# A change to a kernel

A Trainium2 kernel in Tile. Each change is traced through the code before it is run; then its result is given, and at the end why.

## The inputs

From the reference program:

~~~python
D_MODEL = 1024
BATCH = 1
SEQ = 256
DEPTH = 2
D_MIX = D_MODEL
CONV_CH = D_MIX // 4
CONV_K = 31
CONV_IN = 2 * CONV_CH
MLA_NOPE = 64
MLA_ROPE = 32
MLA_V = 64
MLA_QK = MLA_NOPE + MLA_ROPE
MLA_OUT = D_MIX // 2
MLA_HEADS = MLA_OUT // MLA_V
MLA_Q_LORA = D_MODEL // 4
MLA_KV_LORA = D_MODEL // 8
MLA_IN = MLA_Q_LORA + MLA_KV_LORA + MLA_ROPE
ROPE_THETA = 10000.0
Q_BLOCK = 128
RWKV_HEAD = 64
RWKV_CH = D_MIX - CONV_CH - MLA_OUT
RWKV_HEADS = RWKV_CH // RWKV_HEAD
DECAY_LORA = 64
ICLR_LORA = 64
GATE_LORA = 128
RWKV_IN = 3 * RWKV_CH + DECAY_LORA + ICLR_LORA + GATE_LORA
IN_COLS = CONV_IN + MLA_IN + RWKV_IN
D_FF = ((8 * D_MODEL // 3 + 127) // 128) * 128
N_EXPERTS = 8
TOP_K = 2
MOE_FF = 7 * D_MODEL // 2
MOE_BLOCK = 256
N_DENSE = (DEPTH + 1) // 2
N_MOE = DEPTH // 2
N_MOD = 6
RMS_EPS = 1e-6
LN_EPS = 1e-5
RWKV_GN_EPS = 64e-5
kernel_name = 'hybrid_parallel_group_block'
~~~

The reference program's inputs, by name, type and shape:

~~~text
x: float32 [1, 256, 1024]
c: float32 [1, 1024]
positions: int32 [1, 256]
ada_w: float32 [1024, 6144]
ada_b: float32 [6144]
ada_layer_bias: float32 [2, 6144]
norm1_g: float32 [2, 1024]
norm2_g: float32 [2, 1024]
w_in: float32 [2, 1024, 1952]
w_out: float32 [2, 1024, 1024]
conv_w: float32 [2, 31, 256]
conv_b: float32 [2, 256]
conv_ln_g: float32 [2, 256]
conv_ln_b: float32 [2, 256]
mla_q_norm_g: float32 [2, 256]
mla_w_uq: float32 [2, 256, 768]
mla_kv_norm_g: float32 [2, 128]
mla_w_ukv: float32 [2, 128, 1024]
qk_norm_q: float32 [2, 96]
qk_norm_k: float32 [2, 96]
rwkv_mu: float32 [2, 1024]
rwkv_w0: float32 [2, 256]
rwkv_w_up: float32 [2, 64, 256]
rwkv_a0: float32 [2, 256]
rwkv_a_up: float32 [2, 64, 256]
rwkv_g_up: float32 [2, 128, 256]
rwkv_k_k: float32 [2, 256]
rwkv_k_a: float32 [2, 256]
rwkv_r_k: float32 [2, 4, 64]
rwkv_ln_g: float32 [2, 256]
rwkv_ln_b: float32 [2, 256]
ffn_w_gate: float32 [1, 1024, 2816]
ffn_w_up: float32 [1, 1024, 2816]
ffn_w_down: float32 [1, 2816, 1024]
moe_router: float32 [1, 1024, 8]
moe_w_gate: float32 [1, 8, 1024, 3584]
moe_w_up: float32 [1, 8, 1024, 3584]
moe_w_down: float32 [1, 8, 3584, 1024]
~~~

## The kernel

This version passes the check below. Parts that the changes do not touch are left out, as marked.

~~~python
import math
from contextlib import ExitStack
import concourse.bass as bass
import concourse.tile as tile
from concourse import mybir
from concourse._compat import with_exitstack
F32 = mybir.dt.float32
F32R = mybir.dt.float32r
BF16 = mybir.dt.bfloat16
I32 = mybir.dt.int32
AF = mybir.ActivationFunctionType
OP = mybir.AluOpType
AX = mybir.AxisListType
PSUM = bass.MemoryType.PSUM
P = 128
T = 256
D = 1024
KD = 8
L = 2
NE = 8
FF = 2816
NFF = FF // 256
MFF = 3584
NG = MFF // 512
# ... lines 25 to 34 left out
HB = 1
# ... lines 36 to 49 left out
WSPLIT = (100, 2)
OSPL = (100, 3)
E_X = (0, 0)
E_Z = (1, 1)
E_R = (1, 0)
E_N = (1, 2)
E_P = (1, 2)
E_Q = (1, 1)
E_T = (0, 0)
E_K = (0, 0)
E_A = (1, 1)
KNOBS = dict(CONV_P=(0, 4, 8, 12, 16), CONV_V=(9, 10, 11, 12, 13, 14, 15, 16), WSPLIT=(2, 3, 4, 100), OSPL=(2, 3, 4, 100), DEPTH_H=(2, 3), ADA_P=(0, 1, 2, 3, 4, 5), AH=(1, 2), LPRE=(2, 3, 4),
             E_X=(0, 1), E_Z=(0, 1), E_R=(0, 1, 2), E_N=(0, 1, 2), E_P=(0, 1, 2), E_Q=(0, 1, 2), E_T=(0, 1), E_K=(0, 1), E_A=(0, 1))
# ... lines 63 to 69 stand in the diff
        ("lb", 48), ("n1", 8), ("n2", 8), ("qn", 2), ("kvn", 1), ("gq", 1), ("gk", 1), ("gr", 64), ("mu", 8), ("a0", 2), ("kk", 2),
        ("ka", 2), ("rk", 2)]
VO, _o = {}, 0
for _n, _w in _VEC:
    VO[_n] = (_o, _w)
    _o += _w
NV = _o
_CST = [("mA", 256), ("mcum", 129), ("lev", 160), ("id32", 32), ("hones", 2), ("ifr", 16)]
CO, _o = {}, 0
for _n, _w in _CST:
    CO[_n] = (_o, _w)
    _o += _w
NC_ = _o
# ... lines 83 to 85 left out
def trunk(ctx: ExitStack, tc: tile.TileContext, A, out, dbg=None, stop=None, soff=0):
    nc = tc.nc
    V, S, G, PE = nc.vector, nc.scalar, nc.gpsimd, nc.tensor
    cst = ctx.enter_context(tc.tile_pool(name="cst", bufs=1))
    big = ctx.enter_context(tc.tile_pool(name="big", bufs=1))
    spl = ctx.enter_context(tc.tile_pool(name="spl", bufs=3))
    sm = ctx.enter_context(tc.tile_pool(name="sm", bufs=2))
    dr = ctx.enter_context(tc.tile_pool(name="dr", bufs=1, space=bass.MemoryType.DRAM))
    ring = ctx.enter_context(tc.tile_pool(name="ring", bufs=RING))
    ps = ctx.enter_context(tc.tile_pool(name="ps", bufs=1, space=PSUM))
    PB = {"mm": 2, "at": 2, "r0": 1, "r1": 1, "pt": 1, "cv": 1}
    FREE4 = ("r0", "r1", "pt", "cv")
    rot = [0]
    def bank(tag, shape, name):
        if tag is None:
            tag = FREE4[rot[0] % 4]
            rot[0] += 1
        return ps.tile(shape, F32, tag=tag, name=name, bufs=PB[tag])
# ... lines 104 to 108 left out
    def wtile(src, n):
        pool, m = rings.pop(0)
        rings.append((pool, m))
        w = pool.tile([P, 2048], F32, tag="w", name="w", bufs=m)
# ... lines 113 to 116 left out
    def drop_ring(pool):
        rings[:] = [r for r in rings if r[0] is not pool]
    def phase_pool(name):
        return tc.tile_pool(name=name, bufs=1, side="right", reuse_waits="tile")
    ccol = cst.tile([P, KD], F32, name="ccol")
    nc.scalar.dma_start(ccol, A["c"])
    x = big.tile([P, 2, D], F32, tag="x", name="x")
# ... lines 124 to 133 left out
    def load_consts():
        cs = big.tile([P, D], F32, tag="cs", name="cs")
        hold.append(cs)
# ... lines 137 to 178 left out
    for l in range(L):
# ... lines 180 to 182 left out
        G.tensor_scalar(g32[:, l], vc(l, "n1", 0, 16), math.sqrt(D), None, OP.mult)
# ... lines 184 to 186 left out
    S.activation(silu, ccol, AF.Tanh, scale=0.5)
    V.tensor_scalar(silu, silu, 0.5, 0.5, OP.mult, OP.add)
    V.tensor_tensor(cpad[:, :, 0], silu, ccol, OP.mult)
    def cond_tiles(ws, tag):
# ... lines 191 to 197 left out
        S.copy(rows[:, :n * P], pb[:, :n * P])
# ... lines 199 to 206 left out
    def ada_rest(pool, a, b):
        for j in range(a, b, 2):
            ws = []
            for i in range(2):
                w = pool.tile([P, D], F32, tag="adw", name="adw", bufs=ADA_B)
                nc.sync.dma_start(w, A["ada"][j + i])
                ws.append(w)
# ... lines 214 to 220 left out
    def gates(l, a):
        pb = bank("pt", [P, 512], "pgate")
        PE.transpose(pb[0:8, 0:P], mod[:, l, a:a + 8], ident)
        g_ = sm.tile([P, T], F32, tag="F", name="g8")[0:8, 0:P]
        S.copy(g_, pb[0:8, 0:P])
        nc.gpsimd.dma_start(grows[l][a // 24], g_)
    def gate_row(l, a, tag):
        t_ = big.tile([P, D], F32, tag=tag, name="g" + tag)
        nc.gpsimd.dma_start(t_, grows[l][a // 24].rearrange("a b -> (a b)").unsqueeze(0).to_broadcast([P, D]))
# ... lines 230 to 233 left out
    def rope_tables():
# ... lines 235 to 255 left out
        for lim, op, dd in ((math.pi, OP.is_gt, -2 * math.pi), (-math.pi, OP.is_lt, 2 * math.pi)):
# ... lines 257 to 265 left out
    def splitw(src, n=1024, shape=None, eng=None, pool=None):
        wh = (pool or spl).tile([P, 1024], F32R, tag="wh", name="wh", bufs=3 if pool in (None, spl) else MSPL)
        wl = wls[0].tile([P, 1024], F32R, tag="wl", name="wl", bufs=wls[1])
        h = wh[:, :n]
        lo = wl[:, :n]
        if shape is not None:
            h = h.rearrange("p (a b) -> p a b", a=shape[0])
            lo = lo.rearrange("p (a b) -> p a b", a=shape[0])
        S.copy(h, src)
        if eng is G and GH > 1:
            a = shape[0] if shape else n
            for i in range(GH):
                c_ = slice(i * a // GH, (i + 1) * a // GH)
# ... lines 279 to 283 left out
        PE.matmul(o, aH, bH, start=start, stop=False)
        PE.matmul(o, aH, bL, start=False, stop=False)
        PE.matmul(o, aL, bH, start=False, stop=stop)
    def squares(xn, ss, t, hf):
        c_ = slice(hf * 512, (hf + 1) * 512)
        S.activation(xn[:, t, c_], x[:, t, c_], AF.Square, accum_out=ss[:, t, hf:hf + 1])
    def norm_front(xn, ss):
        rs = sm.tile([P, 2], F32, tag="rs", name="rs")
        for t in range(2):
            V.tensor_scalar(rs[:, t:t + 1], ss[:, t, 0:1], ss[:, t, 1:2], D * RMS_EPS, OP.add, OP.add)
# ... lines 294 to 296 left out
        for kp in range(4):
            pt = bank(FREE4[kp], [P, 2, T], "pxT")
            for t in range(2):
                for kk in range(2):
                    k = 2 * kp + kk
                    PE.transpose(pt[:, kk, t * P:(t + 1) * P], xn[:, t, k * P:(k + 1) * P], ident)
            xT.append(pt)
        return xT
    def modulate(out_, in_, l, a, k, act=None):
        g, sh = mod[:, l, a + 8 + k:a + 9 + k], mod[:, l, a + k:a + k + 1]
        if k % 2 if act is None else act:
# ... lines 308 to 310 left out
    def norm_k(xT, l, a, k, hH, hL, act=None):
        F = sm.tile([P, T], F32, tag="F", name="F")
        modulate(F, xT[k // 2][:, k % 2], l, a, k, act)
        S.copy(hH[:, k], F)
        V.tensor_tensor(hL[:, k], F, hH[:, k].bitcast(F32), OP.subtract)
    def new_xn():
        return big.tile([P, 2, D], F32, tag="xn", name="xn"), sm.tile([P, 2, 2], F32, tag="ss", name="ss")
# ... lines 318 to 331 left out
    def rproj(l, xT, hH, hL, mx):
        puR = [bank(tg, [P, 2, T], "puR") for tg in ("mm", "mm", "at", "at")]
        wr = None
        if l == 0:
            w2 = mx.tile([P, 4, D], F32, tag="MT", name="w2")
        def stage(k):
            ws = []
            for j in (k, 8 + k):
# ... lines 340 to 342 left out
                elif i < 6:
                    tg = ("smA", "cs")[i - 4]
                    w = big.tile([P, D], F32, tag=tg, name=tg)
                else:
                    w = mx.tile([P, D], F32, tag="adw", name="adw", bufs=ADA_B)
                nc.sync.dma_start(w, A["ada"][j])
                ws.append(w)
            pc = cond_tiles(ws, None)
            V.tensor_tensor(mod[:, 0, k:k + 1], pc[:, 0:1], bias[:, 0, k:k + 1], OP.add)
            V.tensor_scalar(mod[:, 0, 8 + k:9 + k], pc[:, 1:2], bias[:, 0, 8 + k:9 + k], g32[:, 0, k:k + 1], OP.add, OP.mult)
            V.tensor_copy(cond[:, k:k + 1], pc[:, 0:1])
            V.tensor_copy(cond[:, 8 + k:9 + k], pc[:, 1:2])
        if l:
            for k in range(KD):
                norm_k(xT, l, 0, k, hH, hL)
            for i in range(4):
                wr = wtile(A["winR"][l, i], 2048)
                for k4 in range(2):
                    WH, WL = splitw(wr[:, k4 * D:(k4 + 1) * D], eng=G if 2 * i + k4 < LPRE else wsel(WSPLIT[l]))
                    for k in range(4 * k4, 4 * k4 + 4):
                        for h in range(2):
                            c_ = slice((k % 4) * 256 + h * P, (k % 4) * 256 + (h + 1) * P)
# ... lines 365 to 370 left out
        for i, tg in enumerate(("gate", "cB")):
            t_ = big.tile([P, 2, 2, T], F32, tag=tg, name="xS")
            for q in range(2):
                (S.copy, V.tensor_copy)[q](t_[:, q], xT[2 * i + q])
                xS.append(t_[:, q])
        stage(0)
        for k in range(KD):
# ... lines 378 to 382 left out
            WH, WL = splitw(wr[:, (k % 2) * D:(k % 2 + 1) * D])
            for i in range(8):
                o = puR[i // 2][:, i % 2]
                c_ = slice(i * P, (i + 1) * P)
# ... lines 387 to 392 left out
    def mixers(l, hH, hL, puR, mx):
# ... lines 394 to 396 left out
        def cp_(e, v=False):
            return V.tensor_copy if e[l] == 1 or e[l] == 0 and v else S.copy
        def rbank(shape, name):
            rr[0] += 1
            return bank(("r0", "r1")[rr[0] % 2], shape, name)
        def thread_r():
            smA = big.tile([P, D], F32, tag="smA", name="smA")
# ... lines 404 to 440 left out
            psS = bank("cv", [P, 512], "psS")
# ... lines 442 to 449 left out
            S.copy(rsx, rs.unsqueeze(2).to_broadcast([P, 8, 64]))
# ... lines 451 to 462 left out
            for j in range(2):
                pc = rbank([P, 2, 129], "pc")
                for c in range(2):
                    PE.matmul(pc[:, c], th1[:, c, j * P:(j + 1) * P], C("mcum"), start=True, stop=True)
                S.activation(Ep[:, j], pc, AF.Exp)
                S.activation(En[:, j], pc, AF.Exp, scale=-1.0)
# ... lines 469 to 514 left out
            psB = bank("cv", [P, 512], "psB")
# ... lines 516 to 520 left out
            S.copy(bsum, psB[:, :8])
# ... lines 522 to 540 left out
            for c in range(2):
                for h in range(4):
                    j, s = divmod(h, 2)
                    hc = c * 4 + h
                    r0 = 64 * s
                    pa = rbank([P, 4, P], "pA")
                    arhs = AR[r0:r0 + 64, j, c].rearrange("p a t -> p (a t)")
                    PE.matmul(pa[:, 0:2].rearrange("p a t -> p (a t)"), bt[r0:r0 + 64, j, c * P:(c + 1) * P], arhs, start=True, stop=True)
                    PE.matmul(pa[:, 2:4].rearrange("p a t -> p (a t)"), kt[r0:r0 + 64, j, c * P:(c + 1) * P], arhs, start=True, stop=True)
# ... lines 550 to 554 left out
            hss = [slice(c * 4, c * 4 + 4) for c in range(2)]
            rt = ("r0", "r1")
            q32 = [slice(32 * i, 32 * i + 32) for i in range(4)]
            NTl, Rr, Tt, Xx = [], [], [], []
            for c in range(2):
# ... lines 560 to 572 left out
                Xx.append(mx.tile([P, 4, 64], F32, tag=f"X{c}", name="X")[:, :, 0:32])
# ... lines 574 to 639 left out
            pS = bank("r0", [P, 2, 64], "pS")
            for h in range(4):
                j, s = divmod(h, 2)
                r = slice(64 * s, 64 * s + 64)
                PE.matmul(pS[r, j], bktok[:, 1, h * 64:(h + 1) * 64], vtok[:, 0, h * 64:(h + 1) * 64], start=True, stop=False)
                PE.matmul(pS[r, j], bktok[:, 0, h * 64:(h + 1) * 64], WU[0][:, 1, h], start=False, stop=True)
            for j in range(2):
                for s in range(2):
                    r = slice(64 * s, 64 * s + 64)
# ... lines 649 to 657 left out
            for c in range(2):
# ... lines 659 to 669 left out
                V.tensor_reduce(st[:, 0:4], py, AX.X, OP.add)
# ... lines 671 to 675 left out
                V.tensor_reduce(st[:, 4:8], ysq, AX.X, OP.add)
# ... lines 677 to 684 left out
        def thread_m():
# ... lines 686 to 696 left out
            pst = bank("pt", [P, 512], "pst")
# ... lines 698 to 714 left out
            S.copy(krT[0:32], pu[0:32, 1])
            kr0 = mx.tile([P, 2, 32], F32, tag="kr0", name="kr0")
            pst = bank("pt", [P, 512], "pst")
            for t in range(2):
                PE.transpose(pst[:, 32 + 32 * t:64 + 32 * t], krT[0:32, t * P:(t + 1) * P], ident[0:32, 0:32])
            S.copy(kr0, pst[:, 32:96].rearrange("p (t d) -> p t d", t=2))
# ... lines 721 to 735 left out
            r1 = r12[:, 0]
# ... lines 737 to 745 left out
            rope(krr[:, 0:1], kr0[:, 0:1], tb[:, 1, 0], 1, r1[:, 0:1], r2[:, 0:1])
            rope(krr[:, 1:2], kr0[:, 1:2], tb[:, 1, 1], 1, r1[:, 0:1], r2[:, 0:1])
# ... lines 748 to 752 left out
            for t in range(2):
                for hf in range(2):
                    pq = bank("at", [P, 512], "pq")
# ... lines 756 to 759 left out
                    pk = bank("at", [P, 512], "pk")
# ... lines 761 to 765 left out
                V.tensor_reduce(s8[:, 0, t], j1, AX.X, OP.add)
                rope(q[:, t, :, 64:96], q[:, t, :, 64:96], tb[:, 0, t], 8, r1, r2)
# ... lines 768 to 770 left out
                V.tensor_reduce(s8[:, 1, t], j2, AX.X, OP.add)
# ... lines 772 to 780 left out
            def head_a(h):
                if h % 4 == 0:
                    kf = mx.tile([P, 2, 4, 96], F32, tag="kf", name="kf")
                    qk["kf"] = kf
                    for t in range(2):
                        r_ = s8[:, 1, t, h:h + 4]
                        (G if E_K[l] else V).tensor_tensor(kf[:, t, :, 0:64], kv[:, t, h:h + 4, 0:64], r_.unsqueeze(2).to_broadcast([P, 4, 64]), OP.mult)
                        (G if E_K[l] else V).tensor_tensor(kf[:, t, :, 64:96], krr[:, t:t + 1].to_broadcast([P, 4, 32]), r_.unsqueeze(2).to_broadcast([P, 4, 32]), OP.mult)
                qkT = qkTs[h % 2]
                pt = bank("mm", [P, 2, T], "ptq")
                for i, (src, hh) in enumerate(((q, h), (qk["kf"], h % 4))):
                    for t in range(2):
                        PE.transpose(pt[:96, i, t * P:(t + 1) * P], src[:, t, hh], ident)
                S.activation(qkT[:96, 0], pt[:96, 0], AF.Copy, scale=gq[:96, l, 0:1])
                (V.tensor_scalar(qkT[:96, 1], pt[:96, 1], gq[:96, l, 1:2], None, OP.mult) if E_Q[l] == 1 or E_Q[l] == 0 and h % 2 else
                 S.activation(qkT[:96, 1], pt[:96, 1], AF.Copy, scale=gq[:96, l, 1:2]))
                psc = bank("at", [P, 512], "psc")
# ... lines 798 to 801 left out
                mxx = sm.tile([P, 4], F32, tag="mxx", name="mxx", bufs=4)
                V.tensor_reduce(mxx[:, 0:1], psc[:, 0:128], AX.X, OP.max)
                V.tensor_reduce(mxx[:, 1:2], psc[:, 128:384], AX.X, OP.max)
                V.scalar_tensor_tensor(mxx[:, 0:2], mxx[:, 0:2], -1.0, s8[:, 0, :, h], OP.mult, OP.mult)
                pe = mx.tile([P, 384], F32, tag="pe", name="pe", bufs=DEPTH_H[l])
# ... lines 807 to 810 left out
            def head_b(h, psc, pe, mxx):
                ppt = bank(("pt", "cv")[h % 2], [P, 4, P], "ppt")
# ... lines 813 to 824 left out
            for h in range(8):
                hq.append((h, *head_a(h)))
                yield
                if len(hq) == DEPTH_H[l]:
                    head_b(*hq.pop(0))
# ... lines 830 to 835 left out
        def thread_c():
# ... lines 837 to 843 left out
            S.copy(ca, pua)
# ... lines 845 to 856 left out
            pcv = bank("cv", [P, 2, T], "pcv") if npe else None
# ... lines 858 to 885 left out
            pm = bank("cv", [P, 512], "pm")
# ... lines 887 to 892 left out
            pvv = bank("cv", [P, 512], "pvv")
# ... lines 894 to 899 left out
            pm2 = bank("cv", [P, 512], "pm2")
# ... lines 901 to 913 left out
        def drive(threads):
            p0 = tc.cur_priority
            live = [[g, a, float(n), 0, p0 + b] for g, a, n, b in threads]
            while live:
# ... lines 918 to 930 left out
        S.copy(mixH[:, 0:2], yc)
        V.tensor_tensor(mixL[:, 0:2], yc, mixH[:, 0:2].bitcast(F32), OP.subtract)
        dump(f"yc{l}", yc)
        for j2 in range(2):
            pt = bank(("cv", "pt")[j2], [P, 2, T], "ptm")
            for jj in range(2):
                for t in range(2):
                    PE.transpose(pt[:, jj, t * P:(t + 1) * P], ot[:, t, (2 * j2 + jj) * P:(2 * j2 + jj + 1) * P], ident)
            S.copy(mixH[:, 2 + 2 * j2:4 + 2 * j2], pt)
            V.tensor_tensor(mixL[:, 2 + 2 * j2:4 + 2 * j2], pt, mixH[:, 2 + 2 * j2:4 + 2 * j2].bitcast(F32), OP.subtract)
        for c in range(2):
            pt = bank(("r0", "r1")[c], [P, 2, P], "ptr")
            c_ = slice(c * P, (c + 1) * P)
            for j in range(2):
                PE.transpose(pt[:, j], yt[:, c, j * P:(j + 1) * P], ident)
            S.copy(mixH[:, 6:8, c_], pt)
            V.tensor_tensor(mixL[:, 6:8, c_], pt, mixH[:, 6:8, c_].bitcast(F32), OP.subtract)
        return mixH, mixL
    def gated_add(acc, gb, sq, ts=(0, 1)):
        xn, ss = sq
        for t in ts:
            for hf in range(2):
                cs_ = slice(hf * 512, (hf + 1) * 512)
                tmp = xn[:, t, cs_]
                V.tensor_tensor(tmp, acc[t][hf], gb[:, cs_], OP.mult)
                V.tensor_tensor(x[:, t, cs_], x[:, t, cs_], tmp, OP.add)
                squares(xn, ss, t, hf)
    def accs():
        return [[bank(tg, [P, 512], "acc") for _ in range(2)] for tg in ("mm", "at")]
    def outproj(l, mixH, mixL, gb, sq):
# ... lines 961 to 963 left out
        def mm(k, t, WH, WL):
            ts_ = slice(t * P, (t + 1) * P)
            for hf in range(2):
                cs_ = slice(hf * 512, (hf + 1) * 512)
                mm3(acc[t][hf], mixH[:, k, ts_], mixL[:, k, ts_], WH[:, cs_], WL[:, cs_], k == 0, k == KD - 1)
        last = []
        for k in range(KD):
            if k % 2 == 0:
                w = wt[k // 2]
            W = splitw(w[:, (k % 2) * D:(k % 2 + 1) * D], eng=wsel(OSPL[l]))
# ... lines 974 to 976 left out
            else:
                last.append(W)
        for t in range(2):
            for i in range(3):
                mm(5 + i, t, *last[i])
            gated_add(acc, gb, sq, (t,))
    def dense_ffn(hH, hL, fp, sq):
        acc = accs()
        pend = None
        def down(p, last, ts=(0, 1), W=None):
            f, H, Lo, wd, kk = p
            WH, WL = W or splitw(wd[:, kk * D:(kk + 1) * D])
            for t in ts:
                ts_ = slice(t * P, (t + 1) * P)
                for hf in range(2):
                    cs_ = slice(hf * 512, (hf + 1) * 512)
                    mm3(acc[t][hf], H[:, ts_], Lo[:, ts_], WH[:, cs_], WL[:, cs_], f == 0, last)
        for i in range(NFF):
# ... lines 995 to 997 left out
            if i == NFF - 3:
                gates(0, 40)
                gb = gate_row(0, 40, "smA")
# ... lines 1001 to 1004 left out
            for kk in range(2):
# ... lines 1006 to 1011 left out
                sgt = fp.tile([P, T], F32, tag="sgt", name="sgt", bufs=2)
                S.activation(sgt, pgu[:, 0], AF.Silu)
                V.tensor_tensor(sgt, sgt, pgu[:, 1], OP.mult)
                H = fp.tile([P, T], F32R, tag="h1H", name="h1H", bufs=2)
                Lo = fp.tile([P, T], F32R, tag="h1L", name="h1L", bufs=2)
                S.copy(H, sgt)
                V.tensor_tensor(Lo, sgt, H.bitcast(F32), OP.subtract)
                if pend is not None and f < 2 * NFF - 1:
                    down(pend, False)
                    pend = None
                pend = [pend, (f, H, Lo, wd, kk)] if pend else (f, H, Lo, wd, kk)
        W = [splitw(p[3][:, p[4] * D:(p[4] + 1) * D]) for p in pend]
        for t in range(2):
            for i in range(2):
                down(pend[i], i == 1, (t,), W[i])
            gated_add(acc, gb, sq, (t,))
    rg = cst.tile([P, KD, NE], F32, name="rg")
    shr = cst.tile([P, NE], F32, name="shr")
    def router_gain():
        V.tensor_tensor(rg, router, mod[:, 1, 24:32].unsqueeze(2).to_broadcast([P, KD, NE]), OP.mult)
        V.tensor_reduce(shr, rg.rearrange("p k e -> p e k"), AX.X, OP.add)
        pb = bank("pt", [P, 512], "pshr")
# ... lines 1034 to 1036 left out
    def logits(xn, ss):
        xF = big.tile([P, 2, KD, P], F32, tag="hH", name="xF")
        pl = bank("mm", [P, 512], "pl")
        for t in range(2):
            for k4 in range(2):
                k_ = slice(4 * k4, 4 * k4 + 4)
                pt = bank(FREE4[2 * t + k4], [P, 4, P], "pxT")
                for kk in range(4):
                    k = 4 * k4 + kk
                    PE.transpose(pt[:, kk], x[:, t, k * P:(k + 1) * P], ident)
                if k4:
                    S.copy(xF[:, t, k_], pt)
                else:
                    V.tensor_copy(xF[:, t, k_], pt)
# ... lines 1051 to 1053 left out
        V.scalar_tensor_tensor(rs, ss[:, :, 0], D * RMS_EPS, ss[:, :, 1], OP.add, OP.add)
# ... lines 1055 to 1057 left out
        po = bank("at", [P, 512], "plt")
# ... lines 1059 to 1063 left out
    def moe(xn, gb, mp, pl, rs):
        mA = C("mA").rearrange("p (f t) -> p f t", f=2)
        csm = mp.tile([P, NCM], F32, tag="csm", name="csm")
        nc.scalar.dma_start(csm, A["csm"])
        iota = csm[:, 0:P]
        pr = mp.tile([P, 2, NE], F32, tag="pr", name="pr")
        lm = mp.tile([P, 2, 2], F32, tag="lm", name="lm")
        for t in range(2):
            V.scalar_tensor_tensor(pr[:, t], pl[:, t * NE:(t + 1) * NE], rs[:, t:t + 1], shr, OP.mult, OP.add)
        V.tensor_reduce(lm[:, :, 0], pr, AX.X, OP.max)
        V.tensor_tensor(pr, pr, lm[:, :, 0:1].to_broadcast([P, 2, NE]), OP.subtract)
        S.activation(pr, pr, AF.Exp)
        dm = mp.tile([P, 1], F32, tag="dm", name="dm")
        S.activation(dm, pr[:, 0, 0:1], AF.Silu)
        a = mp.tile([P, 2, NE, NE], F32, tag="ra", name="ra")
        b = mp.tile([P, 2, NE, NE], F32, tag="rb", name="rb")
        mlo = csm[:, 128:256].rearrange("p (t e f) -> p t e f", t=2, e=NE)
        sel = mp.tile([P, 2, NE], F32, tag="sel", name="sel")
# ... lines 1082 to 1084 left out
        V.tensor_reduce(sel, a, AX.X, OP.add)
        V.tensor_scalar(sel, sel, 1.5, None, OP.is_lt)
        pp = bank("cv", [P, 512], "pp")
# ... lines 1088 to 1090 left out
        slot = mp.tile([P, 2, NE], F32, tag="slot", name="slot")
        V.tensor_scalar(slot, sel, -1000.0, 1000.0 + soff, OP.mult, OP.add)
        V.tensor_tensor(slot, slot, pp[:, 0:2 * NE].rearrange("p (t e) -> p t e", t=2), OP.add)
        dump("slot", slot)
        wgt = mp.tile([P, 2, NE], F32, tag="wgt", name="wgt")
        V.tensor_tensor(wgt, pr, sel, OP.mult)
        V.tensor_reduce(lm[:, :, 1], wgt, AX.X, OP.add)
        V.reciprocal(lm[:, :, 1], lm[:, :, 1])
        V.tensor_tensor(wgt, wgt, lm[:, :, 1:2].to_broadcast([P, 2, NE]), OP.mult)
        dump("wgt", wgt)
        npre = len(rings)
        pn = bank("cv", [P, 512], "pn")
        for t in range(2):
            PE.matmul(pn[:, 0:NE], ones, sel[:, t], start=(t == 0), stop=(t == 1))
        cmx = mp.tile([P, NE + 1], F32, tag="cmx", name="cmx")
        V.tensor_copy(cmx[:, 0:NE], pn[:, 0:NE])
        V.tensor_reduce(cmx[:, NE:], pn[:, 0:NE], AX.X, OP.max)
        am = mp.tile([P, 16], F32, tag="am", name="am")
        ami = mp.tile([P, 2], I32, tag="ami", name="ami")
# ... lines 1110 to 1117 stand in the diff
        which = nc.values_load(ami[0:1, 0:1], min_val=0, max_val=len(ARMS))
        tc.switch_hint({e: which for e in mybir.ALL_ENGINES}, len(ARMS) + 1, label="moe")
        x32 = [mp.tile([P, 4, P], F32, tag=f"x32{i}", name="x32") for i in range(2)]
        xHL = [(t[:, 0], t[:, 1]) for t in (big.tile([P, 2, KD, P], F32R, tag="hH", name="xHL"),)]
        xHL.append(tuple(big.tile([P, KD, P], F32R, tag=t, name=n) for t, n in (("smA", "xH"), ("gate", "xL"))))
        ohTs = [mp.tile([P, 2, P], F32R, tag=f"ohT{i}", name="ohT") for i in range(3)]
        sws = [mp.tile([P, 1], F32, tag=f"sw{i}", name="sw") for i in range(3)]
        def positions():
            sq3 = [P, NE, NE]
            a3, b3, perm = a[:, 0], a[:, 1], b[:, 0]
            rk = mp.tile([P, NE], F32, tag="rk", name="rk")
            V.tensor_scalar(cmx[:, 0:1], cmx[:, 0:1], 1000.0, None, OP.add)
            c3 = cmx[:, 0:NE]
            V.tensor_tensor(a3, c3.unsqueeze(1).to_broadcast(sq3), c3.unsqueeze(2).to_broadcast(sq3), OP.subtract)
            V.scalar_tensor_tensor(b3, a3, 0.0, mlo[:, 0], OP.is_equal, OP.mult)
            V.scalar_tensor_tensor(a3, a3, 0.0, b3, OP.is_gt, OP.add)
            V.tensor_reduce(rk, a3, AX.X, OP.add)
            V.tensor_tensor(perm, rk.unsqueeze(1).to_broadcast(sq3), csm[:, 0:NE].unsqueeze(2).to_broadcast(sq3), OP.is_equal)
            slotP = mp.tile([P, 2, NE], F32, tag="slotP", name="slotP")
            wgtP = mp.tile([P, 2, NE], F32, tag="wgtP", name="wgtP")
            co = mp.tile([P, NE], F32, tag="co", name="co")
            coi = mp.tile([P, NE], I32, tag="coi", name="coi")
            for o, i in ((co, csm[:, 0:NE]), (slotP[:, 0], slot[:, 0]), (slotP[:, 1], slot[:, 1]), (wgtP[:, 0], wgt[:, 0]), (wgtP[:, 1], wgt[:, 1])):
                V.tensor_tensor(a3, perm, i.unsqueeze(1).to_broadcast(sq3), OP.mult)
                V.tensor_reduce(o, a3, AX.X, OP.add)
# ... lines 1143 to 1157 stand in the diff
                    xt = big.tile([P, KD, P], F32, tag="hL", name="xt")
                    tmp = [xt[:, k] for k in range(KD)]
                else:
                    tmp = [x32[k // 4][:, k % 4] for k in range(KD)]
                pgs = []
            xH, xL = xHL[j % 2]
            for k4 in range(2):
                if n > 64:
                    pg = bank("cv" if r else ("r0", "r1")[k4], [P, 4, P], "pgth")
                    pgs += [pg[:, kk] for kk in range(4)]
                for k in range(4 * k4, 4 * k4 + 4):
                    for t in range(2):
                        PE.matmul(pgs[k], xn[:, t, k * P:(k + 1) * P], oh[:, t, 0:n], start=(t == 0), stop=(t == 1))
                for k in range(4 * k4, 4 * k4 + 4):
                    modulate(tmp[k], pgs[k], 1, 24, k, k4)
                if n > 64:
                    k_ = slice(4 * k4, 4 * k4 + 4)
                    src = xt[:, k_] if r else x32[k4]
# ... lines 1176 to 1187 stand in the diff
                        PE.matmul(po[r_, 256:257], w_[:, t], wgt[:, t, r:r + 1], start=(t == 0), stop=(t == 1))
                V.tensor_copy(ohTs[i], po[:, 0:256].rearrange("p (t s) -> p t s", t=2))
                V.tensor_copy(sws[i], po[:, 256:257])
            return got
        def overflow(fp):
            for e in range(NE):
                s2 = fp.tile([P, 2], F32, tag="s2", name="s2")
                oh = fp.tile([P, 2, P], F32, tag="oh2", name="oh2")
                for t in range(2):
                    V.tensor_scalar(s2[:, t:t + 1], slot[:, t, e:e + 1], -float(P), None, OP.add)
                    V.tensor_scalar(oh[:, t], iota, s2[:, t:t + 1], None, OP.is_equal)
                xg = big.tile([P, KD, P], F32, tag="hL", name="xg")
                for k in range(KD):
                    pg = bank("cv", [P, 512], "pg2")
                    for t in range(2):
                        PE.matmul(pg[:, :P], xn[:, t, k * P:(k + 1) * P], oh[:, t], start=(t == 0), stop=(t == 1))
                    modulate(xg[:, k], pg[:, :P], 1, 24, k)
                ohT = fp.tile([P, 2, P], F32, tag="ohT2", name="ohT2")
                for t in range(2):
                    V.tensor_scalar(oh[:, t], oh[:, t], wgt[:, t, e:e + 1], None, OP.mult)
                po = bank("cv", [P, 512], "po2")
                for t in range(2):
                    PE.transpose(po[:, t * P:(t + 1) * P], oh[:, t], ident)
                V.tensor_copy(ohT, po[:, 0:256].rearrange("p (t s) -> p t s", t=2))
                y = [bank(t_, [P, 512], "y2") for t_ in ("r0", "r1")]
                for g in range(NG):
                    pgu = [bank("mm", [P, 512], "pG2"), bank("at", [P, 512], "pU2")]
                    for pp_, nm in zip(pgu, ("mg", "mu")):
                        for k2 in range(4):
                            w = fp.tile([P, 1024], F32, tag="fw", name="fw", bufs=2)
# ... lines 1218 to 1221 left out
                    h1 = fp.tile([P, 512], F32, tag="h12", name="h12")
                    S.activation(h1, pgu[0], AF.Silu)
                    V.tensor_tensor(h1, h1, pgu[1], OP.mult)
                    pt = bank("cv", [P, 4, P], "pth2")
                    for i in range(4):
                        PE.transpose(pt[:, i], h1[:, i * P:(i + 1) * P], ident)
                    hT = fp.tile([P, 4, P], F32, tag="hT2", name="hT2")
                    V.tensor_copy(hT, pt)
                    for i in range(4):
                        w = fp.tile([P, 1024], F32, tag="fw", name="fw", bufs=2)
                        nc.sync.dma_start(w, A["md"][e, g, i // 2, :, (i % 2) * D:(i % 2 + 1) * D])
                        for hf in range(2):
                            PE.matmul(y[hf], hT[:, i], w[:, hf * 512:(hf + 1) * 512],
                                      start=(g == 0 and i == 0), stop=(g == NG - 1 and i == 3))
                for hf in range(2):
                    cs_ = slice(hf * 512, (hf + 1) * 512)
                    yy = fp.tile([P, 512], F32, tag="yy2", name="yy")
                    V.tensor_tensor(yy, y[hf], gb[:, cs_], OP.mult)
                    for t in range(2):
                        pc = bank("mm", [P, 512], "pc2")
                        PE.matmul(pc, ohT[:, t], yy, start=True, stop=True)
                        V.tensor_tensor(x[:, t, cs_], x[:, t, cs_], pc, OP.add)
        def order_of(e):
            o = []
            for g in range(NG):
                o += [("mg", e, g, 0), ("mu", e, g, 0), ("mg", e, g, 1), ("mu", e, g, 1)]
                if g:
                    o += [("md", e, g - 1, 0), ("md", e, g - 1, 1)]
            return o + [("md", e, NG - 1, 0), ("md", e, NG - 1, 1)]
        slots = []
        for pool, m in rings:
            slots.append(pool.tile([P, 2048], F32, tag="w", name="w", bufs=m))
        turn = [0]
        def load(key, parts=False):
            w, (nm, e, g, hf) = slots[turn[0] % npre], key
            src = A[nm][at[e], g, hf] if e else A[nm][0, g, hf]
            if e:
                src = src.rearrange("o p c -> (o p) c")
            turn[0] += 1
            if parts:
                for i in range(2):
                    nc.sync.dma_start(*(a.rearrange("p (a h c) -> p h a c", a=2, h=2)[:, i] for a in (w, src)))
            else:
                nc.sync.dma_start(w, src)
            return w
# ... lines 1267 to 1273 stand in the diff
        spare = big.tile([P, 2, 512], F32, tag="cs", name="spare")
# ... lines 1275 to 1300 stand in the diff
                assert got[0] == key[0] and got[2:] == key[1:]
                if pre:
                    key, w = pre.pop(0)
                    assert got == key
                    return w
                return load(got, j == NE - 1 and not keys)
            def gateup(g):
                h1 = spare[:, (j * NG + g) % 2]
                if small:
                    pG = bank("mm", [P, 512], "pGU")
                    for hf in range(2):
                        w = [nextw(nm, g, hf) for nm in ("mg", "mu")]
# ... lines 1313 to 1319 stand in the diff
                pG = bank("mm", [P, 512], "pG")
                pU = bank("at", [P, 512], "pU")
                for hf in range(2):
                    for pp_, nm in ((pG, "mg"), (pU, "mu")):
                        w = nextw(nm, g, hf)
                        for q2 in range(2):
                            WH, WL = msplit(w[:, q2 * 1024:(q2 + 1) * 1024])
                            for kk in range(2):
                                k = hf * 4 + q2 * 2 + kk
                                cs_ = slice(kk * 512, (kk + 1) * 512)
                                mm3(pp_, xH[:, k], xL[:, k], WH[:, cs_], WL[:, cs_], k == 0, k == KD - 1)
                S.activation(h1, pG, AF.Silu)
                V.tensor_tensor(h1, h1, pU, OP.mult)
                return h1
            ys = []
            def down(g, h1):
                wds = [nextw("md", g, hf) for hf in range(2)]
# ... lines 1337 to 1344 stand in the diff
                    if g == 0:
                        ys.append(bank(("r0", "r1")[j % 2], [P, 512], "y"))
                    for i in range(4):
                        for hf in range(2):
                            o = (i % 2) * D + hf * 512
                            PE.matmul(ys[0][64 * hf:64 * hf + 64], H[:, i], wds[i // 2][:, o:o + 512], start=g == 0 and i == 0, stop=g == NG - 1 and i == 3)
                    return
                H = mp.tile([P, 4, P], F32R, tag="mH", name="mH", bufs=HB)
                Lo = mp.tile([P, 4, P], F32R, tag="mL", name="mL", bufs=HB)
                S.copy(H, pt)
                V.tensor_tensor(Lo, pt, H.bitcast(F32), OP.subtract)
                if g == 0:
                    ys.extend(bank(t_, [P, 512], "y") for t_ in ("r0", "r1"))
                def mm(i, hf, WH, WL):
                    mm3(ys[hf], H[:, i], Lo[:, i], WH, WL, g == 0 and i == 0, g == NG - 1 and i == 3)
                last = j == NE - 1 and g == NG - 1
                for i in range(2 if last else 4):
                    WH, WL = msplit(wds[i // 2][:, (i % 2) * D:(i % 2 + 1) * D])
                    for hf in range(2):
                        cs_ = slice(hf * 512, (hf + 1) * 512)
                        mm(i, hf, WH[:, cs_], WL[:, cs_])
                if last:
                    for hf in range(2):
                        WH, WL = msplit(wds[1].rearrange("p (a h c) -> p h a c", a=2, h=2)[:, hf], (2, 512))
                        for i in range(2):
                            mm(2 + i, hf, WH[:, i], WL[:, i])
            pend = None
            for g in range(NG):
                h1 = gateup(g)
                if g == 0 and done:
                    done()
                if pend:
# ... lines 1377 to 1391 stand in the diff
                for hf in range(2):
                    yH, yL = yHL[:, 0, hf], yHL[:, 1, hf]
                    V.scalar_tensor_tensor(ys[hf], ys[hf], sw, gb[:, hf * 512:(hf + 1) * 512], OP.mult, OP.mult)
# ... lines 1395 to 1415 stand in the diff
        for hf in range(2):
            squares(*sq, t, hf)
    for l in range(L):
        with ExitStack() as st:
            if l:
                early = ctx.enter_context(phase_pool("early"))
                add_ring(early, EARLY)
            wls[1] = WLB[l]
            wls[0] = st.enter_context(phase_pool(f"wl{l}"))
            with phase_pool(f"mx{l}") as mx:
                xT = norm_front(*sq)
                hH, hL = new_h()
                puR = rproj(l, xT, hH, hL, mx)
# ... lines 1429 to 1432 left out
            gb = gate_row(l, 16, "gate")
            sq = new_xn()
            outproj(l, mixH, mixL, gb, sq)
# ... lines 1436 to 1455 left out
def _consts():
    import numpy as np
# ... lines 1458 to 1474 left out
def _consts_moe():
    import numpy as np
# ... lines 1477 to 1480 left out
def _causal():
    import numpy as np
    p = np.arange(P)
    return np.where(p[None, :] <= p[:, None], 0.0, -1e30).astype(np.float32)
def _pack(i):
    import numpy as np
# ... lines 1487 to 1491 left out
    d["x"] = ac(i["x"].reshape(T, D))
    d["c"] = ac(cm(i["c"].reshape(-1)))
    d["pos"] = ac(cm(i["positions"].reshape(-1)))
    d["ada"] = ac(i["ada_w"].reshape(KD, P, 48, P).transpose(2, 1, 0, 3).reshape(48, P, D))
# ... lines 1496 to 1507 left out
    for l in range(L):
# ... lines 1509 to 1529 left out
        winR.append(np.stack([a.reshape(P, 2048) for a in r]) if l else np.concatenate(r, 2).reshape(P, 4, 2048).transpose(1, 0, 2))
        tiles = [w[:, :, 512:768], w[:, :, 0:256], w[:, :, 256:512]]
        win.append(np.stack([t.reshape(P, 2048) for t in tiles]))
        win2.append(w[:, :, 768:928].reshape(P, 1280))
        a = np.zeros((P, D), np.float32)
# ... lines 1535 to 1539 left out
        smA.append(a)
        put("gr", np.broadcast_to(np.concatenate([i["qk_norm_q"][l][64:], i["qk_norm_k"][l][64:]]), (P, 64)))
        smB.append(i["mla_w_uq"][l].reshape(2, P, 768).transpose(1, 0, 2).reshape(P, 1536))
        smC.append(i["mla_w_ukv"][l])
        wout.append(i["w_out"][l].reshape(4, 2, P, D).transpose(0, 2, 1, 3).reshape(4, P, 2048))
# ... lines 1545 to 1550 left out
    d["fd"] = ac(i["ffn_w_down"][0].reshape(NFF, 2, P, D).transpose(0, 2, 1, 3).reshape(NFF, P, 2048))
    d["router"] = ac(i["moe_router"][0].reshape(KD, P, NE).transpose(1, 0, 2))
    for n, s in (("mg", "moe_w_gate"), ("mu", "moe_w_up")):
        d[n] = ac(i[s][0].reshape(NE, 2, 4, P, NG, 512).transpose(0, 4, 1, 3, 2, 5).reshape(NE, NG, 2, P, 2048))
    d["md"] = ac(i["moe_w_down"][0].reshape(NE, NG, 2, 2, P, D).transpose(0, 1, 2, 4, 3, 5).reshape(NE, NG, 2, P, 2048))
    return d
def kernel(**inputs):
    import concourse.bacc as _bacc
    from concourse.bass_utils import run_bass_kernel_spmd as _run
    arrays = _pack(inputs)
    nc = _bacc.Bacc("TRN2", target_bir_lowering=False, num_devices=1)
    args = {n: nc.dram_tensor(n, a.shape, mybir.dt.from_np(a.dtype), kind="ExternalInput").ap() for n, a in arrays.items()}
    out = nc.dram_tensor("out", (T, D), F32, kind="ExternalOutput").ap()
# ... lines 1564 to 1566 left out
    return r.results[0]["out"].reshape(1, T, D)
~~~

## The check

Each version is built for the chip and then run in the instruction-level simulator with its race detector on. The run must end, and the outputs must be finite and agree with the reference within bounds. A version can fail by a data race, a semaphore race, a deadlock, NaN or inf, wrong values, a read of memory that it has not written, or a refusal by the build. The simulator fills memory that was never written with NaN and refuses most reads of bytes that still belong to an earlier tile. Tile gives a tile its slot at its first write; tiles of one tag take their slots in the order in which the code first writes them, while other ready work may be reordered; a deadlock over slots is found when the kernel is built. The race detector takes semaphore waits and drains, with what follows from them, as order. Queue order serves between TensorE's matmuls and transposes, except in the row-tile case below; on another engine it does not order a compute instruction's write after an earlier compute instruction's read, whatever the distance. It also counts as data races, when nothing orders them, two engines on one PSUM bank and 32-partition quadrant, reads included; two matmuls from different row tiles of one tiling mode into one bank and quadrant; and two Pool instructions in which different Q7 cores both read or both write the same 16 partitions, the cores being counted from each operand's start partition. A wait on an engine's compute instruction covers its earlier compute instructions. Most reads of SBUF or PSUM bytes last written under another tensor's name are refused, padding included.

## Change 1, to the kernel above

~~~diff
--- before.py
+++ after.py
@@ -63,7 +63,23 @@
 KL = dict(ADA_P=(0,), AH=(0,), LPRE=(1,))
 SCHED = (((4, 1.2, 0), (16, 3, 1000), (16, 3, 20000), (14, 1.5, 0)), ((0, 1.2, 10000), (10, 0.8, 20000), (0, 1.2, 300), (12, 1.0, 10000)))
 LARGE = (2, 3, 4, 7)
-ARMS = [(t0, k) for t0 in range(2) for k in LARGE]
+ARMS = [(t0, k, m) for t0 in range(2) for k in LARGE for m in range(3 if k < 7 else 1)]
+def _order(t0, k, m):
+    import itertools
+    need = {2: 1.22, 1: 0.89, 0: 0.46}
+    kinds = [2] * k + [0] * m
+    kinds += [1] * (NE - 1 - len(kinds))
+    best = None
+    for seq in sorted(set(itertools.permutations(kinds))):
+        lead, t = 0.27, 0.0
+        for kd in (1 + t0,) + seq:
+            t += max(need[kd], 1.0 - lead)
+            lead = min(max(lead + need[kd] - 1.0, 0.0), 0.27)
+        c = (round(t, 6), lead)
+        if best is None or c < best[0]:
+            best = c, seq
+    pools = {2: list(range(1, k + 1)), 1: list(range(k + 1, NE - m)), 0: list(range(NE - m, NE))}
+    return [(0, 1 + t0)] + [(pools[kd].pop(0), kd) for kd in best[1]]
 DEC = math.exp(-0.5)
 MID = 63
 _VEC = [("cw", 62), ("cb", 2), ("clg", 2), ("clb", 2),
@@ -1110,8 +1126,16 @@
         V.tensor_scalar(am[:, 0:NE], cmx[:, 0:NE], 64.0, None, OP.is_gt)
         V.tensor_reduce(am[:, 8:9], am[:, 1:NE], AX.X, OP.add)
         V.tensor_scalar(am[:, 9:12], csm[:, LARGE[0]:LARGE[0] + 3], am[:, 8:9], None, OP.is_lt)
-        V.tensor_scalar(am[:, 12:13], am[:, 0:1], float(len(LARGE)), None, OP.mult)
+        V.tensor_scalar(am[:, 9:12], am[:, 9:12], 3.0, None, OP.mult)
+        V.tensor_scalar(am[:, 12:13], am[:, 0:1], float(len(ARMS) // 2), None, OP.mult)
+        few = mp.tile([P, 12], F32, tag="few", name="few")
+        V.tensor_scalar(few[:, 0:NE], cmx[:, 0:NE], 32.0, None, OP.is_le)
+        V.tensor_reduce(few[:, 8:9], few[:, 1:NE], AX.X, OP.add)
+        V.tensor_scalar(few[:, 8:9], few[:, 8:9], 2.0, None, OP.min)
+        V.tensor_scalar(few[:, 9:10], am[:, 8:9], float(LARGE[2]) + 0.5, None, OP.is_lt)
+        V.tensor_tensor(few[:, 10:11], few[:, 8:9], few[:, 9:10], OP.mult)
         V.tensor_reduce(am[:, 13:14], am[:, 9:13], AX.X, OP.add)
+        V.tensor_tensor(am[:, 13:14], am[:, 13:14], few[:, 10:11], OP.add)
         V.tensor_scalar(am[:, 14:15], cmx[:, NE:], float(P - soff), float(len(ARMS)), OP.is_gt, OP.mult)
         V.tensor_tensor(am[:, 15:16], am[:, 13:14], am[:, 14:15], OP.max)
         V.tensor_copy(ami[:, 0:1], am[:, 15:16])
@@ -1143,15 +1167,15 @@
             V.tensor_copy(coi, co)
             return slotP, wgtP, coi
         def gather(r, j, kinds, slot, wgt):
-            n = P if True in kinds else 64
+            n = 32 << max(kinds)
             oh = mp.tile([P, 2, P], F32, tag="oh", name="oh")
             for t in range(2):
                 V.tensor_scalar(oh[:, t, 0:n], iota[:, 0:n], slot[:, t, r:r + 1], None, OP.is_equal)
             o = 64 * (j % 2)
-            small = [x32[k // 4][:, k % 4, o:o + 64] for k in range(KD)]
-            if n == 64:
+            small = [x32[k // 4][:, k % 4, o:o + min(n, 64)] for k in range(KD)]
+            if n <= 64:
                 tmp = small
-                pg = bank("cv", [P, KD, 64], "pgth")
+                pg = bank("cv", [P, KD, n], "pgth")
                 pgs = [pg[:, k] for k in range(KD)]
             else:
                 if r:
@@ -1176,12 +1200,14 @@
                     S.copy(xH[:, k_], src)
                     V.tensor_tensor(xL[:, k_], src, xH[:, k_].bitcast(F32), OP.subtract)
             got = {}
-            for big_ in kinds:
-                i = 2 if big_ and len(kinds) > 1 else j % 2
-                got[big_] = small, xH, xL, ohTs[i], sws[i]
+            for kd in kinds:
+                i = 2 if kd == 2 and len(kinds) > 1 else j % 2
+                got[kd] = small, xH, xL, ohTs[i], sws[i]
                 po = bank("cv", [P, 512], "poh")
-                for r_ in ((slice(0, P),) if big_ else (slice(0, 64), slice(64, P))):
-                    w_ = oh[:, :, 0:P if big_ else 64]
+                m = 32 << kd
+                for r0 in range(0, P, m):
+                    r_ = slice(r0, r0 + m)
+                    w_ = oh[:, :, 0:m]
                     for t in range(2):
                         PE.matmul(po[r_, t * P:(t + 1) * P], w_[:, t], ident, start=True, stop=True)
                     for t in range(2):
@@ -1267,7 +1293,7 @@
         at = {}
         first = order_of(0)
         pre = [(key, load(key)) for key in first[:npre]]
-        gth = gather(0, 0, (False, True), slot, wgt)
+        gth = gather(0, 0, (1, 2), slot, wgt)
         slotP, wgtP, coi = positions()
         for r in range(1, NE):
             at[r] = bass.ds(nc.values_load(coi[0:1, r:r + 1], engines=[mybir.EngineType.SP], min_val=0, max_val=NE - 1), 1)
@@ -1275,26 +1301,22 @@
         turn0 = turn[0]
         for arm in tc.Switch(which, len(ARMS) + 1, hint="moe"):
             turn[0] = turn0
-            t0, k = ARMS[min(arm, len(ARMS) - 1)]
             if arm == len(ARMS):
                 with tc.tile_pool(name="ovf", bufs=1) as fp:
                     overflow(fp)
-            order, many, few = [0], list(range(1, k + 1)), list(range(k + 1, NE))
-            prev = bool(t0)
-            while many or few:
-                prev = bool(many) and (not prev or not few)
-                order.append((many if prev else few).pop(0))
+            order = _order(*ARMS[min(arm, len(ARMS) - 1)])
             with tc.tile_pool(name=f"mp{arm}", bufs=1) as mp2:
                 wls[:] = mp2, MWL
-                experts(mp2, gb, order, [r <= k if r else bool(t0) for r in order], spare, gth, lambda r, j, big_: gather(r, j, (big_,), slotP, wgtP)[big_], order_of, load, list(pre))
-    def experts(mp, gb, order, larges, spare, gth, gather, order_of, load, pre):
+                experts(mp2, gb, order, spare, gth, lambda r, j, kd: gather(r, j, (kd,), slotP, wgtP)[kd], order_of, load, list(pre))
+    def experts(mp, gb, order, spare, gth, gather, order_of, load, pre):
         def msplit(src, shape=None):
             mc[0] += 1
             return splitw(src, 1024, shape, V, mp if mc[0] % (3 + MSPL) >= 3 else spl)
         mc = [0]
-        def expert(j, small, cur, done):
+        def expert(j, kind, cur, done):
+            small = kind < 2
             x32, xH, xL, ohT, sw = cur
-            keys = order_of(order[j])
+            keys = order_of(order[j][0])
             nxt = None
             def nextw(*key):
                 got = keys.pop(0)
@@ -1313,7 +1335,16 @@
                         for q in range(4):
                             k = hf * 4 + q
                             for i in range(2):
-                                PE.matmul(pG[64 * i:64 * i + 64], x32[k], w[i][:, q * 512:(q + 1) * 512], start=k == 0, stop=k == KD - 1)
+                                if kind:
+                                    PE.matmul(pG[64 * i:64 * i + 64], x32[k], w[i][:, q * 512:(q + 1) * 512], start=k == 0, stop=k == KD - 1)
+                                else:
+                                    for a in range(2):
+                                        r0 = 64 * i + 32 * a
+                                        PE.matmul(pG[r0:r0 + 32, 0:256], x32[k], w[i][:, q * 512 + a * 256:q * 512 + (a + 1) * 256], start=k == 0, stop=k == KD - 1)
+                    if not kind:
+                        S.activation(h1[64:128, 0:256], pG[0:64, 0:256], AF.Silu)
+                        V.tensor_tensor(h1[64:128, 0:256], h1[64:128, 0:256], pG[64:128, 0:256], OP.mult)
+                        return h1
                     S.activation(h1[64:128], pG[0:64], AF.Silu)
                     V.tensor_tensor(h1[64:128], h1[64:128], pG[64:128], OP.mult)
                     return h1
@@ -1337,8 +1368,18 @@
                 pt = bank("pt", [P, 4, P], "pth")
                 n = 64 if small else P
                 r_ = slice(P - n, P)
-                for i in range(4):
+                for i in range(4 if kind else 2):
                     PE.transpose(pt[:, i, 0:n], h1[r_, i * P:(i + 1) * P], ident[r_, r_])
+                if kind == 0:
+                    H = mp.tile([P, 4, 64], F32, tag="mS", name="mS", bufs=2)
+                    S.copy(H[:, 0:2], pt[:, 0:2, 0:64])
+                    if g == 0:
+                        ys.append(bank(("r0", "r1")[j % 2], [P, 512], "y"))
+                    for i in range(4):
+                        for q in range(4):
+                            o = (i % 2) * D + q * 256
+                            PE.matmul(ys[0][32 * q:32 * q + 32, 0:256], H[:, i % 2, 32 * (i // 2):32 * (i // 2) + 32], wds[i // 2][:, o:o + 256], start=g == 0 and i == 0, stop=g == NG - 1 and i == 3)
+                    return
                 if small:
                     H = mp.tile([P, 4, 64], F32, tag="mS", name="mS", bufs=2)
                     S.copy(H, pt[:, :, 0:64])
@@ -1377,15 +1418,16 @@
                     down(*pend)
                 pend = (g, h1)
             if j + 1 < NE:
-                nxt = gather(order[j + 1], j + 1, larges[j + 1])
+                nxt = gather(order[j + 1][0], j + 1, order[j + 1][1])
             down(*pend)
             yHL = big.tile([P, 2, 2, 512], F32R, tag="hL", name="yHL")
             if small:
-                yH, yL = yHL[:, 0, 0], yHL[:, 1, 0]
-                y = ys[0]
-                for hf in range(2):
-                    r_ = slice(64 * hf, 64 * hf + 64)
-                    V.scalar_tensor_tensor(y[r_], y[r_], sw[r_], gb[r_, hf * 512:(hf + 1) * 512], OP.mult, OP.mult)
+                n, m = (64, 512) if kind else (32, 256)
+                yH, yL = yHL[:, 0, 0, 0:m], yHL[:, 1, 0, 0:m]
+                y = ys[0][:, 0:m]
+                for q in range(P // n):
+                    r_ = slice(n * q, n * q + n)
+                    V.scalar_tensor_tensor(y[r_], y[r_], sw[r_], gb[r_, q * m:(q + 1) * m], OP.mult, OP.mult)
                 S.copy(yH, y)
                 V.tensor_tensor(yL, y, yH.bitcast(F32), OP.subtract)
             else:
@@ -1395,21 +1437,22 @@
                     S.copy(yH, ys[hf])
                     V.tensor_tensor(yL, ys[hf], yH.bitcast(F32), OP.subtract)
             def combine():
-                for hf in range(2):
-                    cs_ = slice(hf * 512, (hf + 1) * 512)
-                    r_, i = (slice(64 * hf, 64 * hf + 64), 0) if small else (slice(0, P), hf)
+                n, m = ((32, 256), (64, 512), (P, 512))[kind]
+                for q in range(D // m):
+                    cs_ = slice(q * m, (q + 1) * m)
+                    r_, i = (slice(n * q, n * q + n), 0) if small else (slice(0, P), q)
                     for t in range(2):
-                        pc = bank("at", [P, 512], "pcmb")
-                        PE.matmul(pc, ohT[r_, t], yHL[r_, 0, i], start=True, stop=False)
-                        PE.matmul(pc, ohT[r_, t], yHL[r_, 1, i], start=False, stop=True)
+                        pc = bank("at", [P, 512], "pcmb")[:, 0:m]
+                        PE.matmul(pc, ohT[r_, t], yHL[r_, 0, i, 0:m], start=True, stop=False)
+                        PE.matmul(pc, ohT[r_, t], yHL[r_, 1, i, 0:m], start=False, stop=True)
                         V.tensor_tensor(x[:, t, cs_], x[:, t, cs_], pc, OP.add)
                         if j == NE - 1:
                             nc.sync.dma_start(out[t * P:(t + 1) * P, cs_], x[:, t, cs_])
             return nxt, combine
-        cur = gth[larges[0]]
+        cur = gth[order[0][1]]
         done = None
         for j in range(NE):
-            cur, done = expert(j, not larges[j], cur, done)
+            cur, done = expert(j, order[j][1], cur, done)
         done()
     sq = new_xn()
     for t in range(2):
~~~

### Trace

1. The hunks, in order.
- `ARMS` grows from 8 to 20 triples (t0, k, m); `_order` gives each expert a kind: 2 (128 slots), 1 (64) or 0 (32).
- Arm index: new tile `few` [P, 12]; `am[:, 9:12]` times 3; t0 weight 10.
- `gather`: `n = 32 << max(kinds)`; `pgth` is [P, 8, n] in bank `cv`; `poh` is written in blocks of m partitions.
- The pre-gather uses kinds (1, 2); the order comes from `_order`.
- `gateup`, kind 0: four 32-partition outputs in `pG[:, 0:256]`, bank `mm`.
- `down`, kind 0: two transposes into `pt`, tag `mS`, four outputs in `ys[0]`.
- Epilogue and `combine`: kind 0 uses n = 32, m = 256, four q blocks, tag `at`.

2. Arm index. Per t0 the list holds k=2 (m 0..2), k=3, k=4, then k=7 (m=0): 3+3+3+1 = 10, matching `len(ARMS) // 2`. `csm[:, 2:5]` is iota 2, 3, 4, compared `is_lt` with the count c of experts 1 to 7 above 64.
- c=2 gives 0, c=3 gives 3, c=4 gives 6, c≥5 gives 9.
- m = min(few, 2) times (c < 4.5), so m = 0 whenever c ≥ 5.
- The largest value is 10+9 = 19; overflow gives 20 = `max_val`.
- `few[:, 0:8]`, 8, 9 and 10 are each written before their read; column 11 is never read.
- `cmx[:, 0:1]` gets +1000 only later, in `positions`, on the same engine and tile.

3. Are the kind-0 experts the small ones? `positions` ranks experts by descending count, with expert 0 forced to rank 0. `pools[0] = range(NE - m, NE)` takes ranks 7 (and 6), the m smallest. At least m experts have ≤ 32 tokens, so these do. For k=4, m=2 the pools are 1..4, 5, and 6..7: seven experts, as `kinds` requires. `order[0] = (0, 1 + t0)` matches the keys 1 and 2 of `gth`.

4. `gather` with n=32. `oh[:, t, 0:32]` is written and only `0:m` = 0:32 is read. `pg` is [128, 8, 32] fp32, 1 KiB, one bank. Each k group (t=0 start, t=1 stop) finishes before the next start. `small` is `x32[..][:, k%4, o:o+32]` with o = 0 or 64, written by `modulate` and read at the same width as `x32[k]`.

`poh`: r0 = 0, 32, 64, 96, each with lhsT [128, 32]. Columns 0:256 and 256 are written on all 128 partitions before the copies to `ohTs[i]` and `sws[i]`. Each r0 is its own quadrant, and all operands start at row 0, so these are column tiles of one row tile. The Trainium skill, "TensorE: Matmul & The Clock Gate", allows tile positions at 0/32/64/96 and lists a measured 4×4 packing. The same page also notes an unsupported quadrant-3 path in its XBUS table. An output at partition 96 is therefore a residual build risk, not a proven refusal.

5. `gateup`, kind 0. Group (i, a) writes `pG[64i+32a : +32, 0:256]`, quadrant 2i+a. With `start=k == 0` each group clears only its own quadrant, so the four interleaved groups keep their bits. Quadrants 0 and 1 hold gate columns 0:256 and 256:512; quadrants 2 and 3 hold the up halves. Silu of `pG[0:64]` goes to `h1[64:128, 0:256]` and is multiplied by `pG[64:128]`. Rows 64..95 then carry ff 0:256, and rows 96..127 carry ff 256:512. The `tensor_tensor` has one SBUF input and one PSUM input, both at partition 64: legal.

6. `down`, kind 0. Transposes i=0,1 read `h1[64:128, 0:256]`, all written in step 5. `pt[p, i, c]` holds ff i·128+p for c<32 and 256+i·128+p for c≥32. `H[:, i % 2, 32*(i//2):+32]` gives chunks 0, 128, 256, 384 for i = 0..3. The weight `wds[i // 2]` at `(i % 2) * D` is chunk i, which agrees. `H[:, 2:4]` is never read. Output q lies in quadrant q, columns 0:256, weight columns q·256; the start flag acts per quadrant.

7. Epilogue. For q = 0..3, `y[32q:32q+32, 0:256]` is scaled by `sw[r_]` and `gb[r_, q*256:+256]`; `gb` is a broadcast row. All operands start at 32q, with one PSUM tensor input. `yH` and `yL` cover `yHL[:, 0/1, 0, 0:256]` on 128 partitions, exactly what `combine` reads.

8. `combine`, kind 0, values. lhsT `ohT[32q:32q+32, t]` is [32, 128], rhs is [32, 256], out [128, 256], added to `x[:, t, q*256:+256]`. This is correct. For j = 7 the four blocks cover all 1024 output columns.

9. `combine`, banks. Tag `at` has 2 slots, so the tiles run:
- (q0,t0) slot A, (q0,t1) slot B: row tile 0
- (q1,t0) A, (q1,t1) B: row tile 32
- (q2) A, B: row tile 64; (q3) A, B: row tile 96

Do different row tiles of one mode meet in one bank and quadrant unordered? The Trainium skill, "PSUM — Partial Sum Buffer", says different row tiles must not write one bank at once. Tile (q1,t0) is a new tile in slot A. It gets the slot only after (q0,t0) is released, and the release depends on `V.tensor_tensor(x[:, t, cs_], x[:, t, cs_], pc, OP.add)`. That add waits on the second matmul of (q0,t0). So a semaphore chain PE → VectorE → PE orders the pair. The two matmuls inside one tile share `r_`. Across experts, `pU` and the next `pcmb` take the slot by the same release. The suspicion closes.

10. Slots and deadlock. `ys` alternates `r0`/`r1` by j%2. Its reader, the epilogue, runs in the same expert, before a following large expert claims both banks. `done()` runs after the next `gateup(0)`, whose `pU` is released by `V.tensor_tensor(h1, h1, pU, OP.mult)` before `pcmb` needs a second slot. A new sequence such as small, small puts `x32` halves at o = 0 and 64, which are disjoint. `ohTs[j % 2]` for j+1 differs from the one that `combine` j reads. Tag `hL` runs `xt` (j+1), then `yHL` (j), whose `combine` precedes the gather for j+2. No cycle appears.

11. Build size. `few` adds 48 bytes of data per partition. `tc.Switch` now has 21 arms instead of 9, each with pool `mp{arm}` opened and closed. The Trainium skill does not say what limits the arm count. `_order` permutes 7 items (5040 sequences) for 21 arms, a small cost.

12. Weighing. No printed line shows a certain fault. The riskiest new access is the row-tile sequence in `combine`, closed by the add that reads `pc` and releases the slot. The remaining risks are a build refusal of the partition-96 tile position or of the larger switch. The forecast is a pass.

Verdict before the run: it passes the check (chance of passing: 66 in 100).

### Result

The version passed the check. It also gave the right result on a Trainium2 chip.

## Why change 1 passed

A near version failed with a data race:

~~~text
PsumBankConflict: PSUM bank conflict (core 0): PE WRITE(pcmb_31718) and the earlier PE WRITE(pcmb_31718) both use PSUM bank 7, partitions 0-31, and nothing orders them: the earlier instruction is PE instruction #5472 and engine PE is only synchronized with PE instructions through #5445. PSUM collision: two Tensor Engine matmuls from different row tiles (stationary operands at SBUF partitions 0 and 32, tiling mode 32x128) write the same PSUM bank quadrant (partitions 0-127 and 0-127) without ordering. The PE array runs different row tiles of one tiling mode concurrently; on trn2 this is NRT error 1004 (PSUM_COLLISION) at 4 or more fp32 columns per matmul and silently wrong sums at 1-2 columns [cut]
~~~

From that version to this one:

~~~diff
--- before.py
+++ after.py
@@ -1438,18 +1438,12 @@
                     V.tensor_tensor(yL, ys[hf], yH.bitcast(F32), OP.subtract)
             def combine():
-                for hf in range(2):
-                    cs_ = slice(hf * 512, (hf + 1) * 512)
-                    r_, i = (slice(64 * hf, 64 * hf + 64), 0) if small else (slice(0, P), hf)
+                n, m = ((32, 256), (64, 512), (P, 512))[kind]
+                for q in range(D // m):
+                    cs_ = slice(q * m, (q + 1) * m)
+                    r_, i = (slice(n * q, n * q + n), 0) if small else (slice(0, P), q)
                     for t in range(2):
-                        pc = bank("at", [P, 512], "pcmb")
-                        if kind:
-                            PE.matmul(pc, ohT[r_, t], yHL[r_, 0, i], start=True, stop=False)
-                            PE.matmul(pc, ohT[r_, t], yHL[r_, 1, i], start=False, stop=True)
-                        else:
-                            for q in range(2):
-                                r_ = slice(64 * hf + 32 * q, 64 * hf + 32 * q + 32)
-                                o_ = pc[:, q * 256:(q + 1) * 256]
-                                PE.matmul(o_, ohT[r_, t], yHL[r_, 0, 0, 0:256], start=q == 0, stop=False)
-                                PE.matmul(o_, ohT[r_, t], yHL[r_, 1, 0, 0:256], start=False, stop=q == 1)
+                        pc = bank("at", [P, 512], "pcmb")[:, 0:m]
+                        PE.matmul(pc, ohT[r_, t], yHL[r_, 0, i, 0:m], start=True, stop=False)
+                        PE.matmul(pc, ohT[r_, t], yHL[r_, 1, i, 0:m], start=False, stop=True)
                         V.tensor_tensor(x[:, t, cs_], x[:, t, cs_], pc, OP.add)
                         if j == NE - 1:
~~~

The riskiest place was `combine` for kind 0, where `ohT[r_, t]` starts at SBUF partition 0, 32, 64 or 96, so each q is another row tile. The Trainium skill, "PSUM — Partial Sum Buffer", says different row tiles must not write one bank at once, and the message states the same rule.

The near version allocated `pc = bank("at", [P, 512], "pcmb")` once per (hf, t) and wrote `pc[:, q * 256:(q + 1) * 256]` for q = 0, 1 from rows `64 * hf + 32 * q`. For hf = 0 these are partitions 0 and 32, the pair the message names. Both writes are to `pcmb_31718`, and only queue order stands between them. Disjoint columns do not help, since the conflict is per bank and quadrant.

This version allocates `pc` inside `for q in range(D // m)`, so both matmuls of a tile share `r_`. With `"at": 2`, (q+1, t) reuses a slot only after `V.tensor_tensor(x[:, t, cs_], x[:, t, cs_], pc, OP.add)` has read the earlier tile, and that add waits on its matmuls. The same release protected row tiles 0 and 64 of the small path in the original kernel. The near version on a chip: not run.

The trace in hindsight. Step 9 decided it: one `pcmb` tile per (q, t), with the add releasing the slot. Step 10's remark on `pU` applies only where the next expert is large; a small `gateup` takes no `at` slot. Step 10 is false in calling small, small a new sequence: the original loop already placed the remaining `few` experts in a row once `many` was empty, as for k = 2. Step 3 rested on left-out lines for iota in `csm`, as did step 2. The result settles that the build accepts the partition-96 tile positions and the 21 arms. The pass alone does not name the arm that executed. The near version differs only in `combine`, and its race arose in the kind-0 branch (tiling mode 32x128), so the check's inputs select an arm with m > 0 and the kind-0 path was run.

To carry over. When a change issues matmuls whose 32-row operands start at different SBUF partitions and whose outputs share a quadrant, check that each row tile writes its own PSUM tile, or that a wait or an explicit drain stands between them. Two row tiles of one tiling mode in one bank and quadrant must be ordered by a wait or an explicit drain, as slot reuse behind the add is here; separate columns of one bank are not enough.
